# A change to a kernel

A Trainium2 kernel in raw Bass. Each change is traced through the code before it is run; then its result is given, and at the end why.

## The inputs

From the reference program:

~~~python
D_MODEL = 1024
BATCH = 1
SEQ = 1024
DEPTH = 2
N_HEADS = 8
HEAD_DIM = 64
ATT_WIDTH = N_HEADS * HEAD_DIM
POOL_GROUPS = 4
POOL_WIDTH = D_MODEL - ATT_WIDTH
POOL_GROUP_DIM = POOL_WIDTH // POOL_GROUPS
POOL_WINDOWS = (2, 4, 8, 16)
MIX_WIDTH = ATT_WIDTH + POOL_WIDTH
IN_WIDTH = 3 * ATT_WIDTH + POOL_WIDTH
DILATED_BRANCHES = ((128, 1), (512, 4), (2048, 16))
ROT_DIM = HEAD_DIM // 4
ROPE_THETA = 500000.0
N_EXPERT_GROUPS = 4
EXPERTS_PER_GROUP = 4
N_EXPERTS = N_EXPERT_GROUPS * EXPERTS_PER_GROUP
TOP_K_IN_GROUP = 2
D_EXPERT = D_MODEL // 4
RMS_EPS = 1e-6
NEG_INF = -1e30
kernel_name = "hybrid_dilated_attn_pool_hiermoe"
_drawn_inputs = setup_inputs
def setup_inputs(seed: int = 0) -> dict:
    key = jax.random.key(seed)
    ks = jax.random.split(key, 16)
    f32 = jnp.float32
    nrm = lambda k, shape: jax.random.normal(k, shape, dtype=f32)
    return {
        "x": nrm(ks[0], (BATCH, SEQ, D_MODEL)),
        "norm1_gain": 1.0 + 0.02 * nrm(ks[1], (DEPTH, D_MODEL)),
        "w_in": nrm(ks[2], (DEPTH, D_MODEL, IN_WIDTH)) * D_MODEL ** -0.5,
        "q_norm_gain": 1.0 + 0.02 * nrm(ks[3], (DEPTH, HEAD_DIM)),
        "k_norm_gain": 1.0 + 0.02 * nrm(ks[4], (DEPTH, HEAD_DIM)),
        "w_pool": nrm(ks[5], (DEPTH, POOL_GROUPS, POOL_GROUP_DIM, POOL_GROUP_DIM)) * POOL_GROUP_DIM ** -0.5,
        "pool_scale": 1.0 + 0.02 * nrm(ks[6], (DEPTH, POOL_WIDTH)),
        "w_out": nrm(ks[7], (DEPTH, MIX_WIDTH, D_MODEL)) * MIX_WIDTH ** -0.5,
        "norm2_gain": 1.0 + 0.02 * nrm(ks[8], (DEPTH, D_MODEL)),
        "w_group": nrm(ks[9], (DEPTH, D_MODEL, N_EXPERT_GROUPS)) * D_MODEL ** -0.5,
        "b_group": 0.01 * nrm(ks[10], (DEPTH, N_EXPERT_GROUPS)),
        "w_router": nrm(ks[11], (DEPTH, D_MODEL, N_EXPERTS)) * D_MODEL ** -0.5,
        "b_router": 0.01 * nrm(ks[12], (DEPTH, N_EXPERTS)),
        "w_gate": nrm(ks[13], (DEPTH, N_EXPERTS, D_MODEL, D_EXPERT)) * D_MODEL ** -0.5,
        "w_up": nrm(ks[14], (DEPTH, N_EXPERTS, D_MODEL, D_EXPERT)) * D_MODEL ** -0.5,
        "w_down": nrm(ks[15], (DEPTH, N_EXPERTS, D_EXPERT, D_MODEL)) * D_EXPERT ** -0.5,
    }
def setup_inputs(seed=0):
    import zlib
    import numpy as np
    out = dict(_drawn_inputs(seed))
    spreads = {}
    factors = {'q_norm_gain': 6.743, 'k_norm_gain': 8.0, 'b_group': 2.873, 'b_router': 4.261}
    for name, (base, spread) in spreads.items():
        noise = np.random.default_rng([zlib.crc32(name.encode()), seed]).standard_normal(out[name].shape)
        drawn = base * np.exp(spread * noise) if base else spread * noise
        out[name] = __import__('jax').numpy.asarray(drawn.astype(out[name].dtype))
    for name, factor in factors.items():
        out[name] = (out[name] * factor).astype(out[name].dtype)
    return out
~~~

## The kernel

This version passes the check below. Parts that the changes do not touch are left out, as marked.

~~~python
import math
from contextlib import ExitStack
import numpy as np
import concourse.bass as bass
from concourse import mybir
P = 128
DEPTH, SEQ, D = 2, 1024, 1024
HEADS, HD = 8, 64
ATT = HEADS * HD
NG, GD = 4, 128
POOL_WINDOWS = (2, 4, 8, 16)
BRANCHES = ((128, 1), (512, 4), (2048, 16))
ROT, THETA = HD // 4, 500000.0
EG, EPG = 4, 4
NE, FE = EG * EPG, 256
EPS = 1e-6
NEG = -1e30
T = SEQ // P
K = D // P
PAIRS = HEADS // 2
BLOCKS = (2 * SEQ - NE) // P + NE
ROWS = BLOCKS * P
NR = EG + NE
C_MASK, C_ID, C_LOW, C_ONE = 0, SEQ, SEQ + P, SEQ + 2 * P
# ... lines 25 to 59 left out
    both = np.concatenate([cos, cos], 1), np.concatenate([-sin, sin], 1)
# ... lines 61 to 73 left out
def trunk(nc, x, norm1_gain, w_in, q_norm_gain, k_norm_gain, w_pool, pool_scale, w_out,
# ... lines 75 to 80 left out
    with ctx:
        def sb(name, shape, dt=f32):
            return ctx.enter_context(nc.sbuf_tensor(name, shape, dt))
        def sem(name):
            return ctx.enter_context(nc.semaphore(name))
# ... lines 86 to 88 left out
        xr = sb("x_res", [P, T, D])
# ... lines 90 to 104 left out
        AT_A = (arena_start - big_start) // 4
# ... lines 106 to 117 left out
        ps = ctx.enter_context(nc.psum_tensor("ps", [P, 8, 512], f32))
# ... lines 119 to 142 left out
        AT_E, E_GU, E_ALL = AT_V // 2, K * 2 * FE, K * 2 * FE + 2 * D
        assert AT_E + SLOTS * E_ALL <= AT_Q + 4 * SEQ
        w_gu = [big[:, AT_E + i * E_ALL:AT_E + i * E_ALL + E_GU].rearrange("p (k n) -> p k n", k=K)
# ... lines 146 to 173 left out
        xg = [xr[:, 2 + i, :] for i in range(RING)]
        xgT_hi = nc.alloc_sbuf_tensor_at("xgT_hi", [P, D], f32r, offset=xr_start)[:, :].rearrange("p (k n) -> p k n", n=P)
        xgT_lo = nc.alloc_sbuf_tensor_at("xgT_lo", [P, D], f32r, offset=xr_start + 4 * D)[:, :].rearrange("p (k n) -> p k n", n=P)
        HALF_GU = K * 2 * FE // 2
        gu_hi = [part(f"gu_hi{i}", at, HALF_GU) for i, at in enumerate((0, 2 * HALF_GU, AT_A))]
        gu_lo = [part(f"gu_lo{i}", at + HALF_GU, HALF_GU) for i, at in enumerate((0, 2 * HALF_GU, AT_A))]
# ... lines 180 to 185 left out
        y = [xr[:, 2 + RING + i, :] for i in range(RING)]
        ident = cst[:, C_ID:C_ID + P]
# ... lines 188 to 190 left out
        x_ready = sem("x_ready")
# ... lines 192 to 194 left out
        xt_done = sem("xt_done")
# ... lines 196 to 227 left out
        poolT_ready = sem("poolT_ready")
        pool_top = sem("pool_top")
        pool_split = sem("pool_split")
        wo_split = sem("wo_split")
        cat_top = sem("cat_top")
        cat_ready = sem("cat_ready")
        op_done = sem("op_done")
        op_half = sem("op_half")
        x_half = sem("x_half")
        xt2_half = sem("xt2_half")
        h2T_half = sem("h2T_half")
        xtm_half = sem("xtm_half")
        xg_half = sem("xg_half")
        x_upd = sem("x_upd")
        sd2 = sem("sd2")
        xs2_ready = sem("xs2_ready")
        xt2_done = sem("xt2_done")
        h2T_ready = sem("h2T_ready")
        rt_done = sem("rt_done")
        logits = sem("logits")
        ge_ready = sem("ge_ready")
        ge_exp = sem("ge_exp")
        dm_ready = sem("dm_ready")
        dm_exp = sem("dm_exp")
        chosen = sem("chosen")
        ranked = sem("ranked")
        placed = sem("placed")
        counted = sem("counted")
        located = sem("located")
        listed = sem("listed")
        rows_known = sem("rows_known")
        routed = sem("routed")
        gate_parts = sem("gate_parts")
        gates_listed = sem("gates_listed")
        spare_may = sem("spare_may")
        may_add = sem("may_add")
        may_clear = sem("may_clear")
        gu_loaded = sem("gu_loaded")
# ... lines 266 to 269 left out
        gu_top = sem("gu_top")
        gu_split = sem("gu_split")
# ... lines 272 to 283 left out
        def upto(l, per_layer, n):
            return l * per_layer + n + BIAS
        def upto_added(l, n):
            return l * (16 * BLOCKS) + 16 * n
        s_id = sem("s_id")
# ... lines 289 to 296 left out
        s_dn = [sem(f"s_dn{i}") for i in range(SLOTS)]
        s_xg = [sem(f"s_xg{i}") for i in range(RING)]
        s_base, s_add = sem("s_base"), sem("s_add")
# ... lines 300 to 305 stand in the diff
        class Chain:
            def __init__(self, eng, s):
                self.eng, self.s, self.n = eng, s, 0
# ... lines 309 to 362 left out
        def first(t):
            return isinstance(t, int) and t == 0
# ... lines 365 to 383 left out
        def R(name, inner=None):
            return places[name].rearrange("p (a b) -> p a b", b=inner) if inner else places[name]
        ROW_PARAMS = ((norm1_gain, G1, K), (norm2_gain, G2, K), (pool_scale, PSC, NG))
        block = ctx.enter_context(nc.Block())
# ... lines 388 to 394 stand in the diff
            def load_in(l, i, c):
                win = w_in[ds(l, 1), :, :].rearrange("a (k p) n -> p (a k) n", p=P)
                for g in range(2):
                    k = slice(g * K // 2, (g + 1) * K // 2)
                    sp.dma_start(raw_in[i][:, k, :], win[:, k, c * 512:(c + 1) * 512]).then_inc(s_win[i][g], 16)
            sp.sem_inc(gu_loaded, BIAS)
# ... lines 401 to 403 left out
            sp.dma_start(cst[:, C_ID + P:C_ALL], consts[:, C_ID + P:C_ALL]).then_inc(s_cst, 16)
# ... lines 405 to 409 left out
            with sp.Fori(0, DEPTH) as l:
                wout = w_out[ds(l, 1), :, :].rearrange("a (k p) n -> p (a k) n", p=P)
                with sp.If(l > 0):
# ... lines 413 to 424 stand in the diff
                    for t in range(2, 2 + RING):
                        sp.dma_start(xr[:, t, :], out[t * P:(t + 1) * P, :]).then_inc(s_again[t], 16)
                    for t in range(2, 2 + RING):
                        sp.wait_ge(s_again[t], l * 16)
                        sp.sem_inc(x_ready, 1)
                    sp.wait_ge(s_add, upto_added(l, 0))
                    sp.sem_inc(s_passed, 1)
                    for t in range(2 + RING, T):
                        sp.dma_start(xr[:, t, :], out[t * P:(t + 1) * P, :]).then_inc(s_again[t], 16)
                    for t in range(2 + RING, T):
                        sp.wait_ge(s_again[t], l * 16)
                        sp.sem_inc(x_ready, 1)
# ... lines 437 to 443 left out
                sp.wait_ge(x_ready, upto(l, T, T))
# ... lines 445 to 453 left out
                def load_gu(e):
                    slot = slot_of(e)
                    for w, c in ((w_gate, 0), (w_up, FE)):
                        sp.dma_start(w_gu[slot][:, :, c:c + FE],
# ... lines 458 to 464 left out
                def report_gu(e):
                    sp.wait_ge(s_gu[slot_of(e)], l * (32 * (NE // SLOTS)) + 32 * (e // SLOTS + 1))
                    sp.sem_inc(gu_loaded, 1)
# ... lines 468 to 472 left out
                sp.wait_ge(cat_ready, upto(l, T, T))
# ... lines 474 to 489 left out
                sp.wait_ge(routed, upto(l, 1, 1))
                sp.sem_inc(s_passed, 1)
                for e in range(SLOTS, NE + 2):
                    if e < NE:
                        ended = sp.value_load(start_i[0:1, e - SLOTS + 1:e - SLOTS + 2], min_val=0, max_val=BLOCKS)
                        sp.wait_ge(gu_split, upto(l, 2 * BLOCKS, 2 * ended))
# ... lines 496 to 508 left out
                with sp.If(l < DEPTH - 1):
                    for i, c in ((0, 0), (1, 2)):
                        ended = sp.value_load(start_i[0:1, NE - 3 + i:NE - 2 + i], min_val=0, max_val=BLOCKS)
                        sp.wait_ge(gu_split, upto(l, 2 * BLOCKS, 2 * ended))
                        sp.sem_inc(s_passed, 1)
# ... lines 514 to 519 stand in the diff
            pool.wait_ge(s_ms, 2)
            for s in (x_ready, pooled, wo_split):
                pool.sem_inc(s, BIAS)
            pool.wait_ge(s_x[0], 16)
            pool.sem_inc(x_ready, 1)
            pool.wait_ge(s_win[0][1], 16)
            pool.dma_start(xr[:, 1, :], x[0, P:2 * P, :]).then_inc(s_x[1], 16)
            pool.wait_ge(s_win[1][1], 16)
            for t in range(2, T):
                pool.dma_start(xr[:, t, :], x[0, t * P:(t + 1) * P, :]).then_inc(s_x[t], 16)
            for t in range(1, T):
                pool.wait_ge(s_x[t], 16)
                pool.sem_inc(x_ready, 1)
            pool.dma_start(cst[:, C_MASK:C_ID], consts[:, C_MASK:C_ID]).then_inc(s_mask, 16)
# ... lines 534 to 539 left out
            with pool.Fori(0, DEPTH) as l:
# ... lines 541 to 549 left out
                def pool_group(g):
# ... lines 551 to 564 left out
                    ins = nc.gpsimd.tensor_tensor(out=u[:, PAD:], in0=src[:, PAD:], in1=u[:, PAD:],
                                                  op=ALU.subtract)
# ... lines 567 to 571 left out
                def split_out(h, lo, hi):
                    raw = w_o[h].rearrange("p k n -> p (k n)")
                    for at in range(lo, hi, 512):
                        c = slice(at, at + 512)
                        ch.link(nc.gpsimd.tensor_copy(w_o_hi[h][:, c], raw[:, c]))
                        ins = nc.gpsimd.tensor_tensor(out=w_o_lo[h][:, c], in0=raw[:, c],
                                                      in1=w_o_hi[h][:, c].bitcast(f32), op=ALU.subtract)
# ... lines 579 to 592 left out
                pool.wait_ge(rows_known, upto(l, 1, 1))
                pool.sem_inc(s_passed, 1)
                def load_rows(j, slot, m):
                    if not first(j):
# ... lines 597 to 626 left out
        def _(a_):
            sc = nc.scalar
# ... lines 629 to 639 left out
            def square_x(l, t, par_):
                a_.wait_ge(x_ready, upto(l, T, t + 1))
# ... lines 642 to 646 left out
            def in_high(l, i, halves=range(2)):
                raw = raw_in[i].rearrange("p k n -> p (k n)")
                for g in halves:
                    c = slice(g * HALF_IN, (g + 1) * HALF_IN)
                    a_.wait_ge(s_win[i][g], l * 16 + 16)
                    sc.activation(w_in_hi[i % 2][:, c], raw[:, c], ACT.Copy).then_inc(win_top, 1)
            def first_gain(l):
                sc.activation(par[:, G1:G1 + K], par_flat[:, ds(l * NPAR + G1, K)], ACT.Copy).then_inc(gain_in, 1)
            square_x(0, 0, 0)
            a_.wait_ge(rows_t, 1)
            for src, at, n in ROW_PARAMS:
                sc.activation(par_all[:, :, at:at + n], ps[:, 7, DEPTH * at:DEPTH * (at + n)]
                              .rearrange("p (l n) -> p l n", l=DEPTH), ACT.Copy).then_inc(rows_in, 1)
# ... lines 660 to 664 left out
            with a_.Fori(0, DEPTH) as l:
                ch.restart()
                a_.wait_ge(x_ready, upto(l, T, 1))
                sc.activation(par[:, K:NPAR], par_flat[:, ds(l * NPAR + K, NPAR - K)], ACT.Copy).then_inc(params, 1)
                def evac_turned(h, t, n):
# ... lines 670 to 673 left out
                    sc.activation(dst, ps[:, bank, :].rearrange("p (a c) -> p a c", c=P), ACT.Copy).then_inc(t_evac, 1)
                def heads(a):
                    return slice(HD * a, HD * (a + 1)), slice(HD * (1 - a), HD * (2 - a))
                def q_top(p, a):
                    own, other = heads(a)
                    sc.activation(q_parts[a][own, :], qT[own, p, :], ACT.Copy).then_inc(q_high_in, 1)
                def k_top(p, a, c=slice(0, SEQ)):
                    own, other = heads(a)
                    sc.activation(k_high[a][own, c], kT[own, p, c], ACT.Copy).then_inc(k_high_in, 1)
                def k_other(p, a):
                    own, other = heads(a)
                    sc.activation(k_high[a][other, :], kT[own, p, :], ACT.Copy).then_inc(k_copied, 1)
                def in_act(t, par_, h):
# ... lines 687 to 695 left out
                    sc.activation(sqz, ps[:, 2 + 2 * par_, :].rearrange("p (h c) -> p h c", c=HD), ACT.Square,
# ... lines 697 to 701 left out
                    sc.activation(st[:, 32:40], st[:, 16:24], ACT.Sqrt).then_inc(sdz, 1)
                    if not first(t):
# ... lines 704 to 706 left out
                    if h and last(t, T):
                        a_.wait_ge(t_evac, upto(l, 3 * T, 3 * T - 2))
                        k_top(0, 0, slice(P, SEQ))
                    a_.wait_ge(z_done, upto(l, 4 * T, 2 * n + 2))
                    src = ps[:, 3 + 2 * par_, :]
                    if h == 0:
                        sc.activation(v[:, t, :], src, ACT.Copy, scale=r).then_inc(v_copied, 1)
                    else:
                        sc.activation(u_nat, src.rearrange("p (g c) -> p g c", g=NG), ACT.Copy,
# ... lines 716 to 725 left out
                k_top(0, 0, slice(0, P))
                evac_turned(1, T - 1, 2)
                def exp(m):
# ... lines 729 to 731 left out
                    sc.activation(pr[m % 3][:, 0:nk], pr[m % 3][:, 0:nk], ACT.Exp, scale=-1.0,
                                  bias=st[:, 64 + m % 16:65 + m % 16],
                                  accum_out=st[:, 80 + m % 16:81 + m % 16]).then_inc(p_ready, 1)
                def att_evac(p, halves=range(2)):
                    for h in halves:
                        a_.wait_ge(at_done, upto(l, 2 * PAIRS, p * 2 + h + 1))
                        sc.activation(attT[:, p, h * 512:(h + 1) * 512], ps[:, 4 + h, :], ACT.Copy).then_inc(at_ev, 1)
                exp(0)
                for m in range(ROWS_A):
# ... lines 741 to 747 left out
                    sc.activation(prT[b][:, 0:nb, :], ps[:, 4, 0:nb * P]
                                  .rearrange("p (a c) -> p a c", c=P), ACT.Copy).then_inc(pt0_ev, 1)
# ... lines 750 to 766 left out
                    elif n == 10:
                        a_.wait_ge(poolT_ready, upto(l, 2 * NG, 2 * NG))
                        sc.activation(pool_hi, poolT[:, :, 0:P], ACT.Copy).then_inc(pool_top, 1)
                ch.restart()
                def store_tokens(t, par_):
                    a_.wait_ge(xs2_ready, upto(l, T, t + 1))
                    a_.dma_start(token_rows[ds(t * P, P), :], xs2[par_]).then_inc(s_tok[par_], 16)
                    a_.dma_start(out[ds(t * P, P), :], xr[:, t, :]).then_inc(s_base_last if last(t, T) else s_base, 16)
                def cat_high(t, par_):
                    if not first(t):
                        a_.wait_ge(op_done, upto(l, T, t - 1))
                    ins = sc.activation(cat_hi[par_][:, 0:4, :], attT[:, :, ds(t * P, P)], ACT.Copy)
                    if not first(t):
                        ins = sc.activation(cat_hi[par_][:, 4:8, :], poolT[:, :, ds(t * P, P)], ACT.Copy)
                    ins.then_inc(cat_top, 1)
                a_.wait_ge(pv_done, upto(l, 16 * PAIRS, 16 * PAIRS))
                att_evac(PAIRS - 1, [0])
                a_.wait_ge(at_ev, upto(l, 2 * PAIRS, 2 * PAIRS - 1))
# ... lines 785 to 793 stand in the diff
                    ch.link(sc.activation(junk2, xr[:, t, :], ACT.Square, accum_out=st[:, par_:par_ + 1]))
                    sc.activation(st[:, 2 + par_:3 + par_], st[:, par_:par_ + 1], ACT.Sqrt,
                                      bias=eps, scale=1.0 / D).then_inc(sd2, 1)
# ... lines 797 to 804 stand in the diff
                    for h, (turned, done) in enumerate(((xtm_half, xg_half), (xtm_done, xg_top))):
                        a_.wait_ge(turned, upto(l, BLOCKS if h else 1, 1))
                        sc.activation(xgT_hi[:, 4 * h:4 * h + 4, :], ps[:, h, :].rearrange("p (k n) -> p k n", n=P),
                                      ACT.Copy).then_inc(done, 1)
                def rows_high(t):
                    a_.wait_ge(xtm_done, upto(l, BLOCKS, t + 1))
                    sc.activation(xgT_hi, ps[:, 0:2, :].rearrange("p a (k n) -> p (a k) n", n=P), ACT.Copy)\
                        .then_inc(xg_top, 1)
                def moe_down(t, slot, m):
                    a_.wait_ge(dn_done, upto(l, BLOCKS, t + 1))
                    if not first(t):
                        a_.wait_ge(s_add, upto_added(l, t))
                        a_.sem_inc(s_passed, 1)
                    sc.activation(y[slot][:, 512:1024], ps[:, 5, :], ACT.Copy).then_inc(y1_ready, 1)
                    a_.sem_inc(may_add, 1)
                def moe_act(t, slot, m):
                    if not last(t, BLOCKS):
                        raw = raw_gu(expert_of(t + 1), 1)
# ... lines 823 to 825 left out
                    if not last(t, BLOCKS):
                        a_.wait_ge(gu_half, upto(l, BLOCKS, t + 1))
                        gu_high(raw, t + 1, (slot + 1) % RING, 1)
                    a_.wait_ge(gu_done, upto(l, BLOCKS, t + 1))
                    sc.activation(sg, ps[:, 2, 0:FE], ACT.Silu).then_inc(silu_done, 1)
# ... lines 831 to 833 left out
                    if not first(t):
                        moe_down(t - 1, *before(slot, m))
                    a_.wait_ge(a_t_done, upto(l, BLOCKS, t + 1))
                    sc.activation(aT, ps[:, 3, 0:FE].rearrange("p (k c) -> p k c", c=P), ACT.Copy).then_inc(aT_ready, 1)
                    if not near_end(t, BLOCKS):
                        a_.wait_ge(gu_loaded, upto(l, NE, e2 + 1))
                        gu_high(raw2, t + 2, (slot + 2) % RING, 0)
                def maybe_down(t, slot, m):
                    with a_.If(used > t):
                        a_.wait_ge(silu_done, upto(l, BLOCKS, t + 1))
                        a_.wait_ge(aT_ready, upto(l, BLOCKS, t + 1))
                        if not last(t, BLOCKS):
                            a_.wait_ge(gu_split, upto(l, 2 * BLOCKS, 2 * t + (4 if near_end(t, BLOCKS) else 5)))
# ... lines 847 to 855 left out
                def maybe_act(t, slot, m):
                    with a_.If(used > t):
                        moe_act(t, slot, m)
                    with a_.Else():
                        maybe_down(t - 1, *before(slot, m))
                        a_.sem_inc(silu_done, 1)
                        a_.sem_inc(aT_ready, 1)
# ... lines 863 to 871 stand in the diff
                sc.activation(R("e2"), R("dm"), ACT.Exp).then_inc(dm_exp, 1)
                a_.wait_ge(routed, upto(l, 1, 1))
                a_.sem_inc(s_passed, 1)
# ... lines 875 to 884 left out
                raw = raw_gu(e1, 0)
                a_.wait_ge(gu_loaded, upto(l, NE, e1 + 1))
                gu_high(raw, 1, 1, 0)
                def skip_act(t, m, n):
# ... lines 889 to 891 left out
                    a_.sem_inc(gu_top, halves_ahead(t, n))
# ... lines 893 to 896 left out
                with a_.If(l < DEPTH - 1):
                    ch.restart()
                    sc.activation(st[:, 158:159], eps, ACT.Sqrt)
# ... lines 900 to 906 left out
                    square_x(l + 1, 0, 0)
        @block.vector
        def _(dve):
            ve = nc.vector
            ch = Chain(dve, s_dve)
            for s in (staged, win_split, r_ready, hT_top, hT_ready, var_ready, zqk_free, qk_ready, sm_ready, pt1_ev, o_ev,
                      poolT_ready, pool_split, cat_ready, x_half, h2T_half, x_upd, xs2_ready, h2T_ready, logits, ge_ready, dm_ready, chosen, placed, located, rows_known, routed,
                      xgT_ready, a_ready, y0_ready, gate_parts, gu_split):
                dve.sem_inc(s, BIAS)
            ch.link(ve.memset(wr_all[:, DEPTH * K * NR:], 0.0))
            def rsqrt(ss, sd, r, tmp, scale):
                ch.link(ve.tensor_scalar(tmp, ss, scale, EPS, ALU.mult, ALU.add))
                ch.link(ve.reciprocal(r, sd))
# ... lines 920 to 927 left out
            def gain1_high(l, n):
                dve.wait_ge(xt_done, upto(l, TURNS, turns_to(n)))
# ... lines 930 to 935 left out
            def gain1_low(l, n):
                hi, lo = hT_hi[tile_of(n) % 2], hT_lo[tile_of(n) % 2]
                dve.wait_ge(hT_top, upto(l, TURNS, turns_to(n)))
                for k in range(K):
                    ins = ve.scalar_tensor_tensor(out=lo[:, k, :], in0=ps[:, k // 4, (k % 4) * P:(k % 4 + 1) * P],
                                                  scalar=par[:, G1 + k:G1 + k + 1], in1=hi[:, k, :].bitcast(f32),
                                                  op0=ALU.mult, op1=ALU.subtract)
# ... lines 943 to 946 left out
            def in_low(l, i, halves=range(2)):
                raw = raw_in[i].rearrange("p k n -> p (k n)")
                for g in halves:
                    c = slice(g * HALF_IN, (g + 1) * HALF_IN)
                    dve.wait_ge(win_top, upto(l, 8, 2 * i + g + 1))
                    ve.tensor_tensor(out=w_in_lo[i % 2][:, c], in0=raw[:, c],
                                     in1=w_in_hi[i % 2][:, c].bitcast(f32), op=ALU.subtract).then_inc(win_split, 1)
            def first_q_low(l):
                dve.wait_ge(q_high_in, upto(l, 2 * PAIRS, 1))
                ve.tensor_tensor(out=q_parts[0][HD:P, :], in0=qT[0:HD, 0, :],
                                 in1=q_parts[0][0:HD, :].bitcast(f32), op=ALU.subtract)
# ... lines 958 to 972 left out
            def norm_qk(l, t, par_, h):
# ... lines 974 to 988 left out
                if not first(t):
# ... lines 990 to 1017 left out
            with dve.Fori(0, DEPTH) as l:
# ... lines 1019 to 1071 left out
                def mixed(n):
                    g, h = n // 2, n % 2
                    dve.wait_ge(pm_done, upto(l, 2 * NG, n + 1))
                    ve.tensor_scalar(poolT[:, g, 512 * h:512 * h + 512], ps[:, 2 * h + 1, :],
                                     par[:, PSC + g:PSC + g + 1], None, ALU.mult).then_inc(poolT_ready, 1)
# ... lines 1077 to 1079 left out
                for m in range(ROWS_A):
# ... lines 1081 to 1089 left out
                    if m == ROWS_A - 4:
                        dve.wait_ge(pool_top, upto(l, 1, 1))
                        ve.tensor_tensor(out=pool_lo, in0=poolT[:, :, 0:P], in1=pool_hi.bitcast(f32),
                                         op=ALU.subtract).then_inc(pool_split, 1)
# ... lines 1094 to 1101 left out
                def add_bias(t, par_):
# ... lines 1103 to 1105 left out
                    ve.scalar_tensor_tensor(out=R("lg", NR)[:, ds(t, 1), :],
# ... lines 1107 to 1109 left out
                                            op1=ALU.add).then_inc(logits, 1)
                def last_half(h):
                    c = slice(512 * h, 512 * (h + 1))
                    return ve.tensor_tensor(out=xr[:, T - 1, c], in0=ps[:, 2 + h, :], in1=xr[:, T - 1, c], op=ALU.add)
                def last_gain(h):
                    c = slice(4 * h, 4 * h + 4)
                    return ve.tensor_tensor(out=h2T[1][:, c, :], in0=ps[:, 4 + h, :].rearrange("p (a c) -> p a c", c=P),
                                            in1=spread(par[:, G2 + 4 * h:G2 + 4 * h + 4], P), op=ALU.mult)
                def gain2(t, par_):
                    dve.wait_ge(xt2_done, upto(l, T, t + 1))
                    ve.tensor_copy(h2T[par_], ps[:, 4:6, :].rearrange("p a (k n) -> p (a k) n", n=P)).then_inc(h2T_ready, 1)
                def cat_low(t, par_):
                    dve.wait_ge(cat_top, upto(l, T, t + 1))
                    for c, src in ((0, attT), (4, poolT))[0:1 if first(t) else 2]:
                        ins = ve.tensor_tensor(out=cat_lo[par_][:, c:c + 4, :], in0=src[:, :, ds(t * P, P)],
                                               in1=cat_hi[par_][:, c:c + 4, :].bitcast(f32), op=ALU.subtract)
                    ins.then_inc(cat_ready, 1)
# ... lines 1127 to 1134 left out
                def choose(t):
                    dve.wait_ge(logits, upto(l, T, t + 1))
# ... lines 1137 to 1148 left out
                    ve.scalar_tensor_tensor(out=R("M", NE)[:, t, :].rearrange("p (g e) -> p g e", e=EPG), in0=places,
                                            scalar=2.0, in1=group, op0=ALU.is_lt, op1=ALU.mult).then_inc(chosen, 1)
# ... lines 1151 to 1154 left out
                    dve.wait_ge(chosen, upto(l, T, t + 1))
# ... lines 1156 to 1161 left out
                def place(a, b):
# ... lines 1163 to 1167 left out
                    dve.sem_inc(placed, n)
# ... lines 1169 to 1175 left out
                                                    op0=ALU.mult, op1=ALU.add))
                    for k in range(2):
                        ins = ve.tensor_tensor(out=in_row[k][:, a:b, :], in0=spread(row[:, :, k], P),
# ... lines 1179 to 1184 stand in the diff
                    if not first(t):
                        gain2(t - 1, 1 - par_)
# ... lines 1187 to 1192 stand in the diff
                        last_gain(0).then_inc(h2T_half, 1)
                        dve.wait_ge(op_done, upto(l, T, t + 1))
                        last_half(1).then_inc(x_upd, 1)
                        dve.wait_ge(xt2_done, upto(l, T, t + 1))
                        last_gain(1).then_inc(h2T_ready, 1)
                    else:
                        dve.wait_ge(op_done, upto(l, T, t + 1))
                        ve.tensor_tensor(out=xr[:, t, :], in0=ps[:, 2 * par_:2 * par_ + 2, :].rearrange("p a c -> p (a c)"),
                                         in1=xr[:, t, :], op=ALU.add).then_inc(x_upd, 1)
# ... lines 1202 to 1208 left out
                    ve.scalar_tensor_tensor(out=xs2[par_], in0=xr[:, t, :], scalar=r, in1=gain2_row,
                                            op0=ALU.mult, op1=ALU.mult).then_inc(xs2_ready, 1)
                    if not (first(t) or last(t, T)):
# ... lines 1212 to 1217 left out
                dve.wait_ge(xs2_ready, upto(l, T, T))
# ... lines 1219 to 1233 left out
                ve.tensor_tensor(out=in_block, in0=R("tmp2", 32), in1=spread(cst[:, C_TOK:C_TOK + 2 * T], 32),
                                 op=ALU.mult).then_inc(located, 1)
                gl, el = lg[:, :, 0:EG], lg[:, :, EG:NR]
                ch.link(ve.tensor_reduce(R("gm"), gl, AX.X, ALU.max))
                ch.link(ve.tensor_tensor(out=R("ge", EG), in0=gl, in1=spread(R("gm"), EG), op=ALU.subtract))
                dve.sem_inc(ge_ready, 1)
                dve.wait_ge(listed, upto(l, 1, 1))
                ve.tensor_scalar(row_tok[:, :], ps[:, 2, 0:32], -1.0, float(SEQ), ALU.mult, ALU.add).then_inc(rows_known, 1)
# ... lines 1242 to 1248 left out
                ve.tensor_scalar(block_e[:, :], R("bef"), -1.0, None, ALU.add).then_inc(routed, 1)
                dve.wait_ge(routed, upto(l, 1, 1))
                dve.wait_ge(rows_known, upto(l, 1, 1))
# ... lines 1252 to 1255 left out
                tt(R("dm"), R("m12", 2)[:, :, 1], R("m12", 2)[:, :, 0], ALU.subtract)
                dve.sem_inc(dm_ready, 1)
                ch.link(ve.tensor_scalar(R("spare"), ps[:, 2, 0:32], 0.0, None, ALU.is_equal))
# ... lines 1259 to 1277 stand in the diff
                dve.wait_ge(dm_exp, upto(l, 1, 1))
                ch.link(ve.tensor_scalar(R("rd"), R("e2"), 1.0, None, ALU.add))
# ... lines 1280 to 1304 left out
                gu_low(raw_gu(e1, 0), 1, 1, 0)
# ... lines 1306 to 1311 left out
                def moe_dve(t, slot, m):
                    if first(t):
                        raw, raw2 = raw_gu(e1, 1), raw_gu(e2, 0)
                    elif not last(t, BLOCKS):
                        raw = raw_gu(expert_of(t + 1), 1)
                        if not near_end(t, BLOCKS):
                            raw2 = raw_gu(expert_of(t + 2), 0)
                    if not (first(t) or last(t, BLOCKS)):
                        gu_low(raw, t + 1, (slot + 1) % RING, 1)
# ... lines 1321 to 1325 left out
                    if first(t):
                        gu_low(raw, t + 1, (slot + 1) % RING, 1)
                    if not first(t):
                        y_evac(t - 1, *before(slot, m))
                    if not near_end(t, BLOCKS):
                        gu_low(raw2, t + 2, (slot + 2) % RING, 0)
# ... lines 1332 to 1341 left out
                def maybe_dve(t, slot, m):
                    with dve.If(used > t):
                        moe_dve(t, slot, m)
                    with dve.Else():
                        maybe_evac(t - 1, *before(slot, m))
                        if not last(t, BLOCKS):
                            dve.sem_inc(xgT_ready, 1)
                            dve.sem_inc(gu_split, 1 if near_end(t, BLOCKS) else 2)
                        dve.sem_inc(a_ready, 1)
                def skip_dve(t, m, n):
                    maybe_evac(t - 1, 0, m)
                    dve.sem_inc(xgT_ready, rows_ahead(t, n))
                    dve.sem_inc(gu_split, halves_ahead(t, n))
# ... lines 1355 to 1372 left out
        def _(pe):
            te = nc.tensor
            for s in (xt_done, z_done, tqk_done, s_done, pt0_done, pt1_done, pv_done, at_done, pm_done,
                      op_done, op_half, xt2_half, xtm_half, xt2_done, rt_done, ranked, counted, listed, gates_listed, xtm_done, gu_done, gu_half, a_t_done, dn_done):
                pe.sem_inc(s, BIAS)
            pe.wait_ge(s_id, 16)
            def transposes(bank, srcs):
                for i, src in enumerate(srcs):
                    ins = te.transpose(ps[:, bank + i // 4, (i % 4) * P:(i % 4 + 1) * P], src, ident)
                return ins
            def idle_turns(bank, n):
                for i in range(n):
                    te.transpose(ps[:, bank, (i % 4) * P:(i % 4 + 1) * P], ident, ident)
            def cols(ap, n):
                return [ap[:, i * P:(i + 1) * P] for i in range(n)]
            def xt(l, n):
                if n < T:
                    pe.wait_ge(x_ready, upto(l, T, n + 1))
                transposes(0, cols(xr[:, tile_of(n), :], K)).then_inc(xt_done, 1)
            xt(0, 0)
            pe.wait_ge(s_rows, 3 * 16)
            te.transpose(ps[:, 7, 0:DEPTH * GQK], par_rows, ident[0:DEPTH * GQK, 0:DEPTH * GQK]).then_inc(rows_t, 1)
            with pe.Fori(0, DEPTH) as l:
# ... lines 1396 to 1417 left out
                def turn(h, t, par_):
# ... lines 1419 to 1421 left out
                    transposes(6, cols(zr, 4)).then_inc(tqk_done, 1)
# ... lines 1423 to 1507 left out
                for m in range(ROWS_A):
                    if m + 2 < ROWS_A:
                        if 3 <= (m + 2) // T < 7 and (m + 2) % T in (4, 5):
                            pe.wait_ge(poolT_ready, upto(l, 2 * NG, 2 * ((m + 2) // T - 3) + m % T - 1))
# ... lines 1512 to 1536 left out
                pe.wait_ge(pool_split, upto(l, 1, 1))
# ... lines 1538 to 1541 left out
                def rank(t):
                    pe.wait_ge(chosen, upto(l, T, t + 1))
# ... lines 1544 to 1548 left out
                def xt2(t, par_):
                    pe.wait_ge(xs2_ready, upto(l, T, t + 1))
                    if not first(t):
                        pe.wait_ge(h2T_ready, upto(l, T, t))
                    transposes(4, cols(xs2[par_], K)).then_inc(xt2_done, 1)
                def router(t, par_, ks=range(K)):
                    if ks[-1] == K - 1:
                        pe.wait_ge(h2T_ready, upto(l, T, t + 1))
# ... lines 1557 to 1562 left out
                def out_pe(t, par_, m):
                    if first(t):
                        pe.wait_ge(s_wr, DEPTH * 2 * 16)
                    else:
                        pe.wait_ge(x_upd, upto(l, T, t - 1))
                    pe.wait_ge(cat_top, upto(l, T, t + 1))
                    att_ks = range(K // 2) if first(t) else range(K)
                    project(t, par_, 0, (0, 1), att_ks, opens=not first(t))
                    pe.wait_ge(cat_ready, upto(l, T, t + 1))
                    ins = project(t, par_, 0, (2,), att_ks, closes=True)
                    if last(t, T):
                        ins.then_inc(op_half, 1)
                    if first(t):
# ... lines 1576 to 1580 left out
                    if last(t, T):
                        project(t, par_, 1, (0,), range(K), opens=True)
                        pe.wait_ge(logits, upto(l, T, t - 1))
                        pe.wait_ge(placed, upto(l, T, t - 3))
# ... lines 1585 to 1587 left out
                        pe.wait_ge(x_half, upto(l, 1, 1))
                        transposes(4, cols(xr[:, T - 1, 0:512], 4)).then_inc(xt2_half, 1)
                        project(t, par_, 1, (2,), range(K), closes=True).then_inc(op_done, 1)
                    else:
                        project(t, par_, 1, (0, 1, 2), range(K), opens=True, closes=True).then_inc(op_done, 1)
                        if not first(t):
                            pe.wait_ge(logits, upto(l, T, t - 1))
                            if t >= 4:
                                pe.wait_ge(placed, upto(l, T, t - 3))
# ... lines 1597 to 1601 left out
                pe.wait_ge(placed, upto(l, T, T - 3))
                pe.wait_ge(h2T_half, upto(l, 1, 1))
                router(T - 1, 1, range(K // 2))
                pe.wait_ge(x_upd, upto(l, T, T))
                transposes(5, cols(xr[:, T - 1, 512:1024], 4)).then_inc(xt2_done, 1)
                rank(T - 2)
                router(T - 1, 1, range(K // 2, K))
                pe.wait_ge(chosen, upto(l, T, T))
# ... lines 1610 to 1612 left out
                pe.wait_ge(located, upto(l, 1, 1))
# ... lines 1614 to 1617 left out
                def xtm(t, slot, m):
                    pe.wait_ge(s_xg[slot], l * (16 * USES[slot]) + 16 * (m + 1))
                    if first(t):
                        pe.wait_ge(routed, upto(l, 1, 1))
                    else:
                        pe.wait_ge(xgT_ready, upto(l, BLOCKS, t))
                    rows = cols(xg[slot], K)
                    if first(t):
# ... lines 1626 to 1628 left out
                        transposes(0, rows).then_inc(xtm_done, 1)
                def weights(t):
                    e = pe.value_load(block_e[0:1, ds(t, 1)], min_val=0, max_val=NE - 1)
                    pe.wait_ge(dn_loaded, upto(l, NE, e + 1))
                    return ((e + 2) % SLOTS) * E_ALL + AT_E
                def gate_up(t, slot):
                    for h in range(2):
                        if first(t) and h:
                            pe.wait_ge(xg_top, upto(l, BLOCKS, 1))
                        pe.wait_ge(gu_split, upto(l, 2 * BLOCKS, 2 * t + h + 1))
                        i = (2 * slot + h) % 3
                        for n, (a, b) in enumerate(((xgT_hi, gu_hi[i]), (xgT_hi, gu_lo[i]), (xgT_lo, gu_hi[i]))):
# ... lines 1641 to 1649 left out
                def down(t):
                    pe.wait_ge(aT_ready, upto(l, BLOCKS, t + 1))
                    if not first(t):
# ... lines 1653 to 1670 left out
                def moe_pe(t, slot, m):
                    if first(t):
# ... lines 1673 to 1678 left out
                    if first(t):
# ... lines 1680 to 1682 left out
                    if not first(t):
                        down(t - 1)
                    pe.wait_ge(a_ready, upto(l, BLOCKS, t + 1))
                    transposes(3, cols(act, 2)).then_inc(a_t_done, 1)
# ... lines 1687 to 1713 left out
                    pe.sem_inc(dn_done, n - 1)
                block_steps(pe, used, moe_pe, maybe_pe, skip_pe)
                maybe_down(BLOCKS - 1)
# ... lines 1717 to 1726 stand in the diff
    import concourse.bacc as bacc
    from concourse.bass_utils import run_bass_kernel_spmd
    nc = bacc.Bacc("TRN2", target_bir_lowering=False, num_devices=1)
    arrays = {n: np.ascontiguousarray(inputs[n]) for n in _INS}
    arrays["consts"] = shape_constants()
# ... lines 1732 to 1737 left out
~~~

## The check

Each version is built for the chip and then run in the instruction-level simulator with its race detector on. The run must end, and the outputs must be finite and agree with the reference within bounds. A version can fail by a data race, a semaphore race, a deadlock, NaN or inf, wrong values, a read of memory that it has not written, or a refusal by the build. The simulator fills memory that was never written with NaN and refuses most reads of bytes that still belong to an earlier tile. The race detector takes semaphore waits and drains, with what follows from them, as order. Queue order serves between TensorE's matmuls and transposes, except in the row-tile case below; on another engine it does not order a compute instruction's write after an earlier compute instruction's read, whatever the distance. It also counts as data races, when nothing orders them, two engines on one PSUM bank and 32-partition quadrant, reads included; two matmuls from different row tiles of one tiling mode into one bank and quadrant; and two Pool instructions in which different Q7 cores both read or both write the same 16 partitions, the cores being counted from each operand's start partition. A wait on an engine's compute instruction covers its earlier compute instructions. Most reads of SBUF or PSUM bytes last written under another tensor's name are refused, padding included.

## Change 1, to the kernel above

~~~diff
--- before.py
+++ after.py
@@ -300,6 +300,8 @@
         s_base_last = sem("s_base_last")
         s_gain2 = sem("s_gain2")
         s_again = [sem(f"s_again{t}") for t in range(T)]
+        s_first = [sem(f"s_first{h}") for h in range(2)]
+        first_half = sem("first_half")
         s_ms = sem("s_ms")
         s_dve, s_act, s_pool = sem("s_dve"), sem("s_act"), sem("s_pool")
         USES = [(BLOCKS + RING - 1 - i) // RING for i in range(RING)]
@@ -388,7 +390,6 @@
         @block.sync
         def _(sp):
             sp.dma_start(xr[:, 0, :], x[0, 0:P, :]).then_inc(s_x[0], 16)
-            sp.dma_start(ident, consts[:, C_ID:C_ID + P]).then_inc(s_id, 16)
             for src, at, n in ROW_PARAMS:
                 sp.dma_start(par_rows[DEPTH * at:DEPTH * (at + n), :], src.rearrange("l (k p) -> (l k) p", p=P))\
                     .then_inc(s_rows, 16)
@@ -413,12 +414,17 @@
                     used = sp.value_load(start_i[0:1, NE:NE + 1], min_val=2 * SEQ // P, max_val=BLOCKS)
                     sp.wait_ge(s_add, upto_added(0, used))
                     sp.sem_inc(s_passed, 1)
-                    for t in range(2):
-                        sp.dma_start(xr[:, t, :], out[t * P:(t + 1) * P, :]).then_inc(s_again[t], 16)
+                    for h in range(2):
+                        c = slice(512 * h, 512 * (h + 1))
+                        sp.dma_start(xr[:, 0, c], out[0:P, c]).then_inc(s_first[h], 16)
+                    sp.dma_start(xr[:, 1, :], out[P:2 * P, :]).then_inc(s_again[1], 16)
                     sp.sem_inc(spare_may, 1)
-                    for t in range(2):
-                        sp.wait_ge(s_again[t], l * 16)
-                        sp.sem_inc(x_ready, 1)
+                    sp.wait_ge(s_first[0], l * 16)
+                    sp.sem_inc(first_half, 1)
+                    sp.wait_ge(s_first[1], l * 16)
+                    sp.sem_inc(x_ready, 1)
+                    sp.wait_ge(s_again[1], l * 16)
+                    sp.sem_inc(x_ready, 1)
                     for i in range(RING):
                         sp.wait_ge(s_xg[i], l * (16 * USES[i]))
                         sp.sem_inc(s_passed, 1)
@@ -514,6 +520,7 @@
                         load_in((l + 1) % DEPTH, i, c)
         @block.gpsimd
         def _(pool):
+            pool.dma_start(ident, consts[:, C_ID:C_ID + P]).then_inc(s_id, 16)
             ch = Chain(pool, s_pool)
             nc.gpsimd.memset(st[:, 159:160], EPS).then_inc(s_ms, 1)
             nc.gpsimd.memset(start_i[:, :], BLOCKS).then_inc(s_ms, 1)
@@ -785,9 +792,17 @@
                 cat_high(0, 0)
                 att_evac(PAIRS - 1, [1])
                 a_.wait_ge(at_ev, upto(l, 2 * PAIRS, 2 * PAIRS))
+                def gu_high(raw, t, slot, h):
+                    sc.activation(gu_hi[(2 * slot + h) % 3], raw, ACT.Copy).then_inc(gu_top, 1)
+                def first_expert(h):
+                    return w_gu[2][:, h * K // 2:(h + 1) * K // 2, :].rearrange("p k n -> p (k n)")
                 def out_act(t, par_, m):
                     if not last(t, T):
                         cat_high(t + 1, 1 - par_)
+                    else:
+                        a_.wait_ge(gu_loaded, upto(l, NE, 1))
+                        a_.wait_ge(op_half, upto(l, 1, 1))
+                        gu_high(first_expert(0), 0, 0, 0)
                     a_.wait_ge(x_upd, upto(l, T, t + 1))
                     if not (first(t) or last(t, T)):
                         store_tokens(t - 1, 1 - par_)
@@ -797,8 +812,6 @@
                 steps(a_, T, out_act, ch)
                 store_tokens(T - 2, T % 2)
                 store_tokens(T - 1, (T - 1) % 2)
-                def gu_high(raw, t, slot, h):
-                    sc.activation(gu_hi[(2 * slot + h) % 3], raw, ACT.Copy).then_inc(gu_top, 1)
                 def expert_of(t):
                     return a_.value_load(block_e[0:1, ds(t, 1)], min_val=0, max_val=NE - 1)
                 def first_rows_high():
@@ -863,9 +876,7 @@
                         if not last(t, BLOCKS):
                             a_.sem_inc(gu_top, 1 if near_end(t, BLOCKS) else 2)
                             a_.sem_inc(xg_top, 1)
-                a_.wait_ge(gu_loaded, upto(l, NE, 1))
-                for h in range(2):
-                    gu_high(w_gu[2][:, h * K // 2:(h + 1) * K // 2, :].rearrange("p k n -> p (k n)"), 0, 0, h)
+                gu_high(first_expert(1), 0, 0, 1)
                 a_.wait_ge(ge_ready, upto(l, 1, 1))
                 sc.activation(R("ee"), R("ge"), ACT.Exp).then_inc(ge_exp, 1)
                 a_.wait_ge(dm_ready, upto(l, 1, 1))
@@ -1179,6 +1190,13 @@
                                                in1=cst[:, C_JJ:C_JJ + P].unsqueeze(1).to_broadcast([P, n, P]),
                                                op=ALU.is_equal)
                     ch.link(ins)
+                def gu_low(raw, t, slot, h):
+                    dve.wait_ge(gu_top, upto(l, 2 * BLOCKS, 2 * t + h + 1))
+                    i = (2 * slot + h) % 3
+                    ve.tensor_tensor(out=gu_lo[i], in0=raw, in1=gu_hi[i].bitcast(f32), op=ALU.subtract)\
+                        .then_inc(gu_split, 1)
+                def first_expert(h):
+                    return w_gu[2][:, h * K // 2:(h + 1) * K // 2, :].rearrange("p k n -> p (k n)")
                 def out_dve(t, par_, m):
                     if not last(t, T):
                         cat_low(t + 1, 1 - par_)
@@ -1187,6 +1205,7 @@
                     if last(t, T):
                         dve.wait_ge(op_half, upto(l, 1, 1))
                         last_half(0).then_inc(x_half, 1)
+                        gu_low(first_expert(0), 0, 0, 0)
                         add_bias(t - 1, 1 - par_)
                         choose(t - 1)
                         dve.wait_ge(xt2_half, upto(l, 1, 1))
@@ -1259,19 +1278,13 @@
                 tt(R("spare"), R("spare"), cst[:, C_SPARE:C_SPARE + 32], ALU.mult)
                 ch.link(ve.scalar_tensor_tensor(out=row_dst[:, :], in0=R("spare"), scalar=float(SEQ), in1=ps[:, 2, 0:32],
                                                 op0=ALU.add, op1=ALU.subtract))
-                def gu_low(raw, t, slot, h):
-                    dve.wait_ge(gu_top, upto(l, 2 * BLOCKS, 2 * t + h + 1))
-                    i = (2 * slot + h) % 3
-                    ve.tensor_tensor(out=gu_lo[i], in0=raw, in1=gu_hi[i].bitcast(f32), op=ALU.subtract)\
-                        .then_inc(gu_split, 1)
                 def expert_of(t):
                     return dve.value_load(block_e[0:1, ds(t, 1)], min_val=0, max_val=NE - 1)
                 def rows_evac(t):
                     dve.wait_ge(xg_top, upto(l, BLOCKS, t + 1))
                     ve.tensor_tensor(out=xgT_lo, in0=ps[:, 0:2, :].rearrange("p a (k n) -> p (a k) n", n=P),
                                      in1=xgT_hi.bitcast(f32), op=ALU.subtract).then_inc(xgT_ready, 1)
-                for h in range(2):
-                    gu_low(w_gu[2][:, h * K // 2:(h + 1) * K // 2, :].rearrange("p k n -> p (k n)"), 0, 0, h)
+                gu_low(first_expert(1), 0, 0, 1)
                 dve.wait_ge(ge_exp, upto(l, 1, 1))
                 ch.link(ve.tensor_reduce(R("gs"), R("ee", EG), AX.X, ALU.add))
                 ch.link(ve.reciprocal(R("pt"), R("gs")))
@@ -1717,10 +1730,13 @@
                 with pe.If(l < DEPTH - 1):
                     pe.wait_ge(s_add, upto_added(0, used))
                     pe.sem_inc(s_passed, 1)
-                    idle_turns(6, 24)
+                    idle_turns(6, 18)
                     pe.wait_ge(xgT_ready, upto(l + 1, BLOCKS, 0))
                     pe.sem_inc(s_passed, 1)
-                    xt(l + 1, 0)
+                    pe.wait_ge(first_half, 1)
+                    transposes(0, cols(xr[:, 0, 0:512], 4))
+                    pe.wait_ge(x_ready, upto(l + 1, T, 1))
+                    transposes(1, cols(xr[:, 0, 512:1024], 4)).then_inc(xt_done, 1)
 _INS = ["x", "norm1_gain", "w_in", "q_norm_gain", "k_norm_gain", "w_pool", "pool_scale", "w_out", "norm2_gain",
         "w_group", "b_group", "w_router", "b_router", "w_gate", "w_up", "w_down"]
 def kernel(**inputs):
~~~

### Trace

1. Hunks in order.
- Semaphores: adds `s_first[0..1]` and `first_half`.
- SP prologue: drops the `ident` DMA (`s_id`).
- SP reload at l > 0: tile 0 of `xr` arrives in two column halves on `s_first[h]`, tile 1 on `s_again[1]`. `first_half` gets one increment and `x_ready` two.
- Pool prologue: issues the `ident` DMA first.
- ACT out phase: `gu_high` and `first_expert` defined earlier. The last out step waits `gu_loaded`, `op_half` and writes `gu_hi[0]`.
- ACT: old `gu_high` definition removed. The later pair of splits becomes only h = 1, without its own `gu_loaded` wait.
- DVE: `gu_low` defined earlier, and `gu_lo[0]` written in the last out step after `last_half(0)`. The later pair becomes h = 1 only.
- PE layer end: 18 idle turns in bank 6. `xt(l + 1, 0)` becomes two groups of four transposes, banks 0 and 1.

2. `ident` on the Pool queue. `pool.dma_start(ident, ...).then_inc(s_id, 16)` is the only producer shown; PE does `pe.wait_ge(s_id, 16)`. The Trainium skill (DMA page) says the full 16 means the data has landed, for SWDGE as for HWDGE. The two other constant DMAs write `C_ID + P:C_ALL` and `C_MASK:C_ID`, both disjoint from `C_ID:C_ID + P`. No cast, no transpose, so the queue is legal. Closed.

3. Reload counts. The branch runs only at l = 1. `s_first[0]` and `s_first[1]` each receive one DMA, 16, and SP waits `l * 16` = 16 on each. With one DMA per semaphore, mixed completions cannot satisfy a wait. `x_ready` increments: one after `s_first[1]`, one after `s_again[1]`, RING for tiles 2 to 1+RING, T-2-RING for the rest, T = 8 in total as before. The first increment follows both half waits in SP order, so `square_x(l + 1, 0, 0)`, waiting for 8+1 plus BIAS, sees all 1024 columns.
Does a waiter on `s_again[0]` remain? The printed loops use t from 2 up, plus index 1. Lines 437 to 443 are left out; no printed line waits on index 0.

4. WAR on tile 0. `xgT_hi` shares the bytes of `xr[:, 0, :]`. Both half DMAs come after `sp.wait_ge(s_add, upto_added(0, used))`, the gate the old DMA had. Every accumulate of a used block follows that block's gate/up matmuls, whose reads of `xgT_hi` are thus past. The source `out[0:P, c]` is also covered, all additions having landed. Both halves are written under the name `xr`, so a transpose of columns 0..511 reads bytes last written as `xr`.

5. PE at the layer end. At l = 0 it waits `first_half` ≥ 1. The semaphore starts at 0, has no BIAS, and SP raises it once at l = 1. Could this deadlock, SP needing PE first? SP reaches it after `s_add`, in its own loop pass. PE raises nothing between that and its wait that SP's printed lines need; it already waited for `x_ready` there. Only tile 0's first half is required, which is less than before.
`transposes(0, 4 columns)` gives bank 0 + i//4 = 0 for i = 0..3; `transposes(1, ...)` gives bank 1 with the same column offsets. That is the same layout as eight sources from bank 0. `xt_done` rises once, on the last transpose; PE matmuls complete in program order (TensorE page), so it covers both groups.
Former readers of banks 0 and 1 are ACT's rows split and DVE's `rows_evac`. The kept wait `xgT_ready, upto(l + 1, BLOCKS, 0)` precedes the first transpose and covers both, since `rows_evac` waits for `xg_top`. The idle turns stay in bank 6, six fewer. Closed.

6. ACT's early split: which trip? `last(t, T)` selects t = 7. ACT waits `gu_loaded` ≥ 16l+1+BIAS, then `op_half` ≥ l+1+BIAS, and writes `gu_hi[(0)%3]` = `gu_hi[0]`, floats 0..2047 of big (HALF_GU = 8·512/2 = 2048). DVE writes `gu_lo[0]`, floats 2048..4095.
Counts: `gu_top` takes 1 here and 2 from `gu_high(first_expert(1), 0, 0, 1)`. DVE waits 2·0+0+1 = 1, then 2. `gu_split` follows likewise, and PE waits 2·0+h+1. Order matches.

7. Does the early write hit live bytes? `op_half` is attached to the closing matmul of `project(t, par_, 0, (2,), ...)` at t = 7, after passes 0 and 1 of half 0. It therefore covers every read of the half-0 output weights. A half of the split weights is 8·512 = 4096 floats, exactly `gu_hi[0]` plus `gu_lo[0]`. The layout of `w_o_hi` and `w_o_lo` (lines 119 to 142) is left out, so their being at float 0 is not shown. If they are, nothing else used in the out phase (cat parts, `xs2`, `h2T`, `junk2`) can share those bytes, for they were live together already. If a half-1 weight lay there, `project(t, par_, 1, ...)` would race. No printed line points to that. DVE has its own `op_half` wait before `gu_lo[0]`, so that WAR is covered the same way.

8. h = 1: `gu_hi[1]` starts at float 4096. ACT writes it after `a_.wait_ge(x_upd, upto(l, T, 8))` in the last step; `x_upd` 8 follows DVE's `op_done` 8, so half 1 is finished. The removed `gu_loaded` wait is still present in the last out step, earlier on the same engine, for the same expert. DVE's `gu_lo[1]` follows `gu_top` 2. Closed.

9. Deadlock in the last step. ACT needs `op_half`. PE before it needs `cat_top` 8 and `cat_ready` 8 (both produced in step 6 from `t + 1`) and `x_upd` 6. DVE at step 7 gives `x_half`, then waits `gu_top` 1, which depends on PE and SP only. PE meanwhile has `x_half`, `logits` 6 and `placed` 4. `add_bias(t - 1)` at step 7 gives logits 7, so 6 came in step 6. No cycle there.

10. The new exposure is `gu_loaded` 1: previously it was needed only after the DVE had run on to `routed`. Is `report_gu(0)` after `sp.wait_ge(routed, ...)`? That would be a cycle, since DVE now waits `gu_top` before `routed`. The printed loop `for e in range(SLOTS, NE + 2)` directly follows the routed wait. With SLOTS = 4, it has 14 trips, 4..17. Sixteen reports are needed; one per trip would make at most 14, so expert 0's likely comes before the wait. The gate printed before that is `cat_ready` 8, met in DVE's step 6. Lines 474 to 489 and 496 to 508 are left out, so a report inside is not seen; the trip count points to the earlier place.

11. Operands: `gu_low` has two SBUF inputs, both from partition 0, so no differing quadrants. ACT and DVE touch SBUF only in the new splits, so no PSUM bank is added. `w_gu[2]` is read by ACT after SP's `gu_loaded` and by DVE after `gu_top`. SP reuses the slot only after `gu_split` reaches 2·ended, which still includes both halves. `gu_low` adds no chain link; its output is read by PE after `gu_split`.

12. Weighing. No fault is established by the printed lines. The riskiest new access is ACT's write of `gu_hi[0]` during the last projection, closed by `a_.wait_ge(op_half, upto(l, 1, 1))` provided the bytes are half 0's. Next is the earlier `gu_loaded` wait, supported by SP's trip count. The forecast is a pass, with a residual risk of a race or a deadlock from unseen placement.

Verdict before the run: it passes the check (chance of passing: 82 in 100).

### Result

The version failed with a data race.

~~~text
PsumBankConflict: PSUM bank conflict (core 0): PE WRITE(ps) and the earlier DVE READ(ps) both use PSUM bank 2, partitions 0-31, and nothing orders them: the earlier instruction is DVE instruction #845 and engine PE is only synchronized with DVE instructions through #842.
Prior Instruction I-5907 : DVE TensorScalarPtr wait:S[s_dve]>=150 out=[dt.int32@arena_set+7872:[[8192, 128], [1, 32]]] in=[dt.float32@arena_set+6816:[[8192, 128], [1, 32]], 1024, dt.float32@ps_set+1024:[[4096, 128], [1, 32]]] op0=AluOpType.add reverse0=False op1=AluOpType.subtract reverse1=False apply_transpose=False is_tensor_scalar_addr=False is_scalar_tensor_tensor=True is_tensor_tensor_scan=False negate_second_output=False  update:S[s_dve]++1
Current Instruction I-10396 :  PE Matmult wait:S[gu_split]>=R[PE_tmp_10393] out=[dt.float32@ps_set+1024:[[4096, 128], [1, 512]]] in=[dt.float32r@gu_hi0_75_set:[[2048, 128], [1, 512]], dt.float32r@xgT_hi_73_set:[[1024, 128], [1, 128]]] start_tensor_calc=True stop_tensor_calc=False tile_size=(128, 128) tile_position=(0, 0) 
~~~

## Trying a fix

The message pairs a PE matmul that waits on `gu_split` and writes bank 2 from `gu_hi[0]` with DVE's earlier `row_dst` instruction, #845, which reads `ps[:, 2, 0:32]`. PE is ordered only up to DVE #842. Before the change, both `first_expert` splits followed `row_dst` on DVE, so the first block's wait for `gu_split` 1 covered that read. Moving `gu_low(first_expert(0), 0, 0, 0)` into the last out step raises count 1 before `row_dst`. The `routed` wait in `xtm` is earlier than the read too. PE therefore needs an order after #845 before its first write to bank 2. Count 2, from `gu_low(first_expert(1), 0, 0, 1)`, still follows `row_dst` and the `spare` read of that bank. Waiting for it in `gate_up` needs no new semaphore and leaves the early split in place.

~~~diff
--- before.py
+++ after.py
@@ -1649,5 +1649,5 @@
                         if first(t) and h:
                             pe.wait_ge(xg_top, upto(l, BLOCKS, 1))
-                        pe.wait_ge(gu_split, upto(l, 2 * BLOCKS, 2 * t + h + 1))
+                        pe.wait_ge(gu_split, upto(l, 2 * BLOCKS, 2 * t + (2 if first(t) else h + 1)))
                         i = (2 * slot + h) % 3
                         for n, (a, b) in enumerate(((xgT_hi, gu_hi[i]), (xgT_hi, gu_lo[i]), (xgT_lo, gu_hi[i]))):
~~~

For block 0, both halves wait for count 2, so the first matmul into bank 2 follows `row_dst`. DVE reaches that count once ACT's `gu_high(first_expert(1), 0, 0, 1)` is done, and neither needs this matmul, so no cycle appears. Later blocks keep their counts. The main remaining risk is a second fault that the stop hid, in layer 1's reload by halves or the early transposes. A pass is likely. Chance of passing: 86 in 100.

The patched version passed the check.

The pass confirms that the missing order behind the `row_dst` read was the fault; the patched version was not run on a chip. The patch cures it but adds more order than needed: block 0's h = 0 matmuls now also wait for the second split, giving up their overlap with it. By the printed lines, a semaphore raised after `row_dst` would be enough. The early first split stays.

## Why change 1 failed

The rule that decides is the check's, and the Trainium skill's PSUM page gives it too: two engines may not use one bank and 32-partition quadrant unordered, reads included. What protected these lines was a side effect of DVE's program order: a wait on an engine's compute instruction covers its earlier compute instructions.

On a chip nothing orders the two either: an overlap raises `PSUM_COLLISION`, and an earlier PE write gives wrong row destinations.

The trace in hindsight. Step 6 only matched counts: "`gu_split` follows likewise, and PE waits 2·0+h+1. Order matches." Step 11 then said "ACT and DVE touch SBUF only in the new splits, so no PSUM bank is added." Both treated `gu_split` as guarding the split weights alone. Neither asked which earlier DVE instructions its first increment used to cover.

The printed code showed it. In the diff's context, `in1=ps[:, 2, 0:32]` stands just above the removed `gu_low` definition, and the removed `for h in range(2)` loop stands below it. That gate/up results lie in bank 2 is printed in `sc.activation(sg, ps[:, 2, 0:FE], ACT.Silu)`.

Step 12's "No fault is established by the printed lines" is therefore false. It ranked the write of `gu_hi[0]` as riskiest, but that was not the fault. The deadlock weighed in step 10 does not occur in the simulator, as the patched version keeps the same early `gu_loaded` wait and passes.

To carry over. When an increment is moved earlier on its engine, list every instruction between its new and old place, and check that each later access of the waiter that conflicts with one of them, any access to the same PSUM bank and quadrant included, is still ordered after it by other waits.
